# A change to a kernel

A Trainium2 kernel in Tile for eight cores. Each change is traced through the code before it is run; then its result is given, and at the end why.

## The inputs

From the reference program:

~~~python
D_MODEL = 1024
BATCH = 1
SEQ = 1024
DEPTH = 1
HEAD_DIM = 64
CONV_CH = 256
CONV_WIDTH = 31
N_Q_HEADS = 12
N_KV_HEADS = 4
Q_PER_KV = N_Q_HEADS // N_KV_HEADS
NSA_WIDTH = N_Q_HEADS * HEAD_DIM
MIX_WIDTH = CONV_CH + NSA_WIDTH
KV_WIDTH = N_KV_HEADS * HEAD_DIM
CMP_LEN = 32
CMP_STRIDE = 16
CMP_HIDDEN = 256
SEL_BLOCK = 64
SEL_TOPK = 8
WINDOW = 512
Q_BLOCK = 64
N_BRANCH = 3
FORCED_BONUS = 1000.0
D_FF = -(-8 * D_MODEL // (3 * 256)) * 256
IN_COLS = 2 * CONV_CH + NSA_WIDTH + 6 * KV_WIDTH + N_BRANCH * N_Q_HEADS
EPS = 1e-6
kernel_name = "hymba_conformer_nsa_alibi_trunk"
_drawn_inputs = setup_float32
def setup_float32(seed: int = 0) -> dict:
    key = jax.random.key(0)
    ks = jax.random.split(key, 20)
    f32 = jnp.float32
    def nrm(k, shape, scale):
        return jax.random.normal(k, shape, f32) * scale
    return {
        "x": nrm(ks[0], (BATCH, SEQ, D_MODEL), 1.0),
        "attn_norm": 1.0 + nrm(ks[1], (DEPTH, D_MODEL), 0.05),
        "w_in": nrm(ks[2], (DEPTH, D_MODEL, IN_COLS), D_MODEL ** -0.5),
        "conv_w": nrm(ks[3], (DEPTH, CONV_WIDTH, CONV_CH), CONV_WIDTH ** -0.5),
        "conv_b": nrm(ks[4], (DEPTH, CONV_CH), 0.01),
        "conv_ln_g": 1.0 + nrm(ks[5], (DEPTH, CONV_CH), 0.05),
        "conv_ln_b": nrm(ks[6], (DEPTH, CONV_CH), 0.01),
        "cmp_k_pe": nrm(ks[7], (DEPTH, CMP_LEN, HEAD_DIM), 0.1),
        "cmp_k_w1": nrm(ks[8], (DEPTH, CMP_LEN, HEAD_DIM, CMP_HIDDEN), (CMP_LEN * HEAD_DIM) ** -0.5),
        "cmp_k_w2": nrm(ks[9], (DEPTH, CMP_HIDDEN, HEAD_DIM), CMP_HIDDEN ** -0.5),
        "cmp_v_pe": nrm(ks[10], (DEPTH, CMP_LEN, HEAD_DIM), 0.1),
        "cmp_v_w1": nrm(ks[11], (DEPTH, CMP_LEN, HEAD_DIM, CMP_HIDDEN), (CMP_LEN * HEAD_DIM) ** -0.5),
        "cmp_v_w2": nrm(ks[12], (DEPTH, CMP_HIDDEN, HEAD_DIM), CMP_HIDDEN ** -0.5),
        "w_out": nrm(ks[13], (DEPTH, MIX_WIDTH, D_MODEL), MIX_WIDTH ** -0.5),
        "ffn_norm": 1.0 + nrm(ks[14], (DEPTH, D_MODEL), 0.05),
        "w_gate_up": nrm(ks[15], (DEPTH, D_MODEL, 2 * D_FF), D_MODEL ** -0.5),
        "w_down": nrm(ks[16], (DEPTH, D_FF, D_MODEL), D_FF ** -0.5),
        "final_norm": 1.0 + nrm(ks[17], (D_MODEL,), 0.05),
    }
def setup_float32(seed=0):
    import zlib
    import numpy as np
    out = dict(_drawn_inputs(seed))
    spreads = {}
    factors = {'conv_b': 8.0,
     'conv_ln_g': 2.922,
     'conv_ln_b': 21.595,
     'cmp_k_pe': 38.743,
     'cmp_v_pe': 2.899}
    for name, (base, spread) in spreads.items():
        noise = np.random.default_rng([zlib.crc32(name.encode()), seed]).standard_normal(out[name].shape)
        drawn = base * np.exp(spread * noise) if base else spread * noise
        out[name] = jnp.asarray(drawn.astype(out[name].dtype))
    for name, factor in factors.items():
        out[name] = (out[name] * factor).astype(out[name].dtype)
    return out
def setup_inputs():
    return {k: jnp.asarray(v).astype(jnp.bfloat16) for k, v in setup_float32(0).items()}
~~~

## The kernel

This version passes the check below. Lines that stand in the diff are not repeated here, as marked.

~~~python
import math
import numpy as np
import ml_dtypes
from concourse import mybir
import concourse.bass as bass
A = mybir.AluOpType
AF = mybir.ActivationFunctionType
AX = mybir.AxisListType
BF = mybir.dt.bfloat16
F32 = mybir.dt.float32
P = 128
D = 1024
DFF = 2816
NEG = -1e30
G8 = [list(range(8))]
NHC = 22
NCH = 11
def input_shard_spec():
    return {
        "cmp_k_w1": (None, None, None, "hbm"),
        "cmp_v_w1": (None, None, None, "hbm"),
        "cmp_k_w2": (None, "hbm", None),
        "cmp_v_w2": (None, "hbm", None),
    }
def _slopes():
    def p2(m):
        s = 2.0 ** (-8.0 / m)
        return [s ** (i + 1) for i in range(m)]
    return np.asarray(p2(8) + p2(16)[0::2][:4], dtype=np.float32)
def _bf(a):
    return np.ascontiguousarray(np.asarray(a, dtype=np.float32).astype(ml_dtypes.bfloat16))
def _tables():
    sl = _slopes().reshape(4, 3)
    hi = sl.astype(ml_dtypes.bfloat16).astype(np.float32)
    lo = sl - hi
    tq = np.zeros((4, 16, 4, 3, 128), np.float32)
# ... lines 37 to 43 stand in the diff
            kt = a - 1 + h
            if kt >= 0:
                for b in range(2):
                    tk[h, 2 * kt + b, a, :, b * 64:(b + 1) * 64] = 1.0
            else:
                tk[h, 20, a] = NEG
            tk[h, 16, a] = 128.0 * kt
            tk[h, 17, a] = 128.0 * kt
# ... lines 52 to 58 stand in the diff
    q = np.arange(128)[:, None]
    k = np.arange(128)[None, :]
    caus = np.where(k <= q, 0.0, NEG)
    edge = np.where(k > q, 0.0, NEG)
    t128 = np.zeros((128, 128 + 256 + 768), np.float32)
    t128[:, :128] = np.eye(128)
    t128[:, 128:256] = caus
    t128[:, 256:384] = edge
    t128[:, 384:768] = np.tile(caus.T, (1, 3))
    t128[:, 768:] = np.tile(edge.T, (1, 3))
    th = np.zeros((2, 128, 4 * 64 + 2 * 16), np.float32)
    n = np.arange(64)[None, :]
    jb = np.arange(16)[None, :]
    for h in range(2):
        for i in range(4):
            t = 128 * (h + 2 * i) + np.arange(128)[:, None]
            th[h, :, i * 64:(i + 1) * 64] = np.where((16 * n + 31 <= t) & (n < 63), 0.0, NEG)
            if i >= 2:
                cur = t // 64
                f = np.where((jb == 0) | (jb == cur) | (jb == cur - 1), 1000.0, 0.0)
                f = np.where(jb <= cur, f, NEG)
# ... lines 80 to 86 stand in the diff
    out = outs[0]
    T = {k: nc.inline_tensor(v, name="tbl_" + k) for k, v in _tables().items()}
    V, S, PE, SY, GP = nc.vector, nc.scalar, nc.tensor, nc.sync, nc.gpsimd
    sy_pid = SY.partition_id()
    sy_half = sy_pid % 2
    sy_g = (sy_pid >> 1).with_bounds(min_val=0, max_val=3)
    v_pid = V.partition_id()
    v_half = v_pid % 2
    v_g2 = (v_pid >> 1).with_bounds(min_val=0, max_val=3) * 2
    x2d = ins["x"][0]
    win = ins["w_in"][0]
    from contextlib import ExitStack
    es = ExitStack()
    with es:
        cst = es.enter_context(tc.sbuf_pool(name="cst", bufs=1))
        ps = es.enter_context(tc.psum_pool(name="ps", bufs=1))
        def s1(shape, dt=F32):
            return ps.tile(shape, dt, name="s1", tag="s1", bufs=2, padded_shape=None)
        def s2(shape, dt=F32):
            return ps.tile(shape, dt, name="s2", tag="s2", bufs=2)
        def trp(shape, dt=BF):
            return ps.tile(shape, dt, name="trp", tag="trp", bufs=1)
# ... lines 109 to 118 stand in the diff
        th = cst.tile([P, 288], BF, name="th")
        ident = t128[:, 0:128]
        mQ = t128[:, 128:384].rearrange("p (m k) -> p m k", m=2)
        mT = t128[:, 384:1152].rearrange("p (m k) -> p m k", m=2)
        xo = cst.tile([P, D], BF, name="xo")
        colsrc = cst.tile([114, 128], BF, name="colsrc")
        cols = cst.tile([P, 114], F32, name="cols")
        mixT = cst.tile([P, 8, 128], BF, name="mixT")
        gfin = cst.tile([P, D], BF, name="gfin")
        p1 = tc.sbuf_pool(name="p1", bufs=1)
        p1p = p1.__enter__()
        xh = p1p.tile([32, D], BF, name="xh")
        wA = p1p.tile([P, 8, 512], BF, name="wA")
        w1 = p1p.tile([P, 2, 16, 128], BF, name="w1")
        wB = p1p.tile([P, 8, 512], BF, name="wB")
        wQ = p1p.tile([P, 8, 768], BF, name="wQ")
        wV = p1p.tile([P, 8, 548], BF, name="wV")
        wC = p1p.tile([P, 8, 512], BF, name="wC")
        w2 = p1p.tile([P, 2, 64], BF, name="w2")
# ... lines 138 to 157 stand in the diff
        for i, nm in enumerate(("cmp_k_w2", "cmp_v_w2")):
            SY.dma_start(out=w2[:, i], in_=ins[nm][0])
        wload(wB[:, :, 0:256], 1792, 2048)
        wload(wB[:, :, 256:512], 2304, 2560)
        for kk in range(4):
            SY.dma_start(out=wQ[:, kk * 2:kk * 2 + 2],
                         in_=win[kk * 256:(kk + 1) * 256, 512:1280].rearrange("(k p) f -> p k f", p=P))
        wload(wV[:, :, 0:256], 2048, 2304)
        wload(wV[:, :, 256:548], 2560, 2852)
# ... lines 167 to 177 stand in the diff
        for kk in range(2):
            SY.dma_start(out=wC[:, kk * 4:kk * 4 + 4],
                         in_=win[kk * 512:(kk + 1) * 512, 0:512].rearrange("(k p) f -> p k f", p=P))
        later = []
        for kk in range(4):
            later.append(SY.dma_start(out=wout[:, 2 * kk:2 * kk + 2],
                                      in_=ins["w_out"][0][kk * 256:(kk + 1) * 256].rearrange("(k p) f -> p k f", p=P)))
        later.append(SY.dma_start(out=gfin[:], in_=ins["final_norm"][None, :].to_broadcast([P, D])))
        def wgu_load(t, c):
            for u in range(2):
                later.append(SY.dma_start(out=t[:, :, u],
                             in_=ins["w_gate_up"][0][:, u * DFF + c * 256:u * DFF + (c + 1) * 256]
                             .rearrange("(k p) f -> p k f", p=P)))
        for c in range(NA):
            wgu_load(wguA[c], c)
        def dep(after, before, why):
            tc.add_manual_dep(after.ins, before.ins.name,
# ... lines 195 to 208 stand in the diff
        h = p1p.tile([P, D], BF, name="h")
        hh = p1p.tile([32, D], BF, name="hh")
        hT = p1p.tile([P, 8, 160], BF, name="hT")
        S.activation(sq[:], xo[:], AF.Square, accum_out=ss[:, 0:1])
        rstd_of(rs[:, 0:1], ss[:, 0:1], P, 1.0 / D)
        V.tensor_scalar(h[:], xo[:], rs[:, 0:1], None, A.mult)
        tp = trp([P, 114])
        PE.transpose(tp[:], colsrc[:], ident[0:114, 0:114])
        V.tensor_copy(cols[:], tp[:])
        tp = trp([P, 8, 128])
        for k in range(8):
            PE.transpose(tp[:, k], h[:, k * 128:(k + 1) * 128], ident)
        V.tensor_tensor(hT[:, :, 32:160], tp[:], cols[:, 0:8].unsqueeze(2).to_broadcast([P, 8, 128]), A.mult)
        def hTo(k):
            return hT[:, k, 32:160]
        sC = p1p.tile([P, 8, 2, 64], BF, name="sC")
        sK = p1p.tile([64, 8, 2, 128], BF, name="sK")
        sQ = p1p.tile([64, 8, 3, 128], BF, name="sQ")
        sV = p1p.tile([P, 8, 137], BF, name="sV")
        rC = p1p.tile([P, 2, 8, 64], BF, name="rC")
        rK = p1p.tile([64, 9, 2, 128], BF, name="rK")
        rQ = p1p.tile([64, 8, 3, 128], BF, name="rQ")
        rV = p1p.tile([P, 9, 137], BF, name="rV")
        GP.memset(rK[:, 0:1], 0.0)
        GP.memset(rV[:, 0:1], 0.0)
        def a2a(dst, src, pat, stream, **kw):
            with tc.collective(replica_groups=G8, shared_outs=[dst], sems=1, stream=stream) as cc:
                (recv,) = cc.sems
                inc = cc.remote_dma_broadcast_einops(dst, src, remote_sem=recv, **{kw.get("kind", "rearrange"): pat})
                cc.wait_inc(recv, inc, acquire=[dst])
        pc = s1([P, 4, 128])
        for t in range(4):
            for k in range(8):
                PE.matmul(pc[:, t], wA[:, k, t * 128:(t + 1) * 128], hTo(k), start=(k == 0), stop=(k == 7))
        sCv = sC[:].rearrange("p (t g h) k u -> p t g h k u", t=2, g=2)
        pcv = pc[:].rearrange("p (k t) (u two) -> p k t u two", k=2, two=2)
        n = 0
        for kind in range(2):
            for gh in range(2):
                for par in range(2):
                    src = pcv[gh * 64:(gh + 1) * 64, kind, :, :, par].unsqueeze(2).to_broadcast([64, 2, 2, 64])
                    dst = sCv[par * 64:(par + 1) * 64, :, gh, :, kind, :]
                    if n % 2 == 0:
                        V.tensor_copy(dst, src)
                    else:
                        S.copy(dst, src)
                    n += 1
        a2a(rC[:], sC[:], "R p S k u -> S p k R u", "c")
        pk = s1([P, 4, 128])
        for t in range(4):
            for k in range(8):
                PE.matmul(pk[:, t], wB[:, k, t * 128:(t + 1) * 128], hTo(k), start=(k == 0), stop=(k == 7))
        sKv = sK[:].rearrange("p (t g h) b u -> p t g h b u", t=2, g=2)
        pkv = pk[:].rearrange("p (b t) u -> p b t u", b=2)
        n = 0
        for b in range(2):
            for gh in range(2):
                src = pkv[gh * 64:(gh + 1) * 64, b].unsqueeze(2).to_broadcast([64, 2, 2, 128])
                dst = sKv[:, :, gh, :, b, :]
                if n % 2 == 0:
                    V.tensor_copy(dst, src)
                else:
                    S.copy(dst, src)
                n += 1
        a2a(rK[:, 1:9], sK[:], "R p S b u -> S p R b u", "k")
        pq = s2([P, 6, 128])
        for t in range(6):
            for k in range(8):
                PE.matmul(pq[:, t], wQ[:, k, t * 128:(t + 1) * 128], hTo(k), start=(k == 0), stop=(k == 7))
        sQv = sQ[:].rearrange("p (g h) r u -> p g h r u", h=2)
        for hd in range(12):
            src = pq[(hd % 2) * 64:(hd % 2) * 64 + 64, hd // 2].unsqueeze(1).to_broadcast([64, 2, 128])
            dst = sQv[:, hd // 3, :, hd % 3, :]
            if hd % 2 == 0:
                V.tensor_scalar(dst, src, 0.125, None, A.mult)
# ... lines 284 to 289 stand in the diff
            PE.matmul(pv_[:], hTo(k), wV[:, k, 0:512], start=(k == 0), stop=(k == 7))
        for k in range(8):
            PE.matmul(pg[:], hTo(k), wV[:, k, 512:548], start=(k == 0), stop=(k == 7))
        sVv = sV[:].rearrange("p (g h) f -> p g h f", h=2)
        for b in range(2):
            src = pv_[:, b * 256:(b + 1) * 256].rearrange("p (g f) -> p g f", g=4).unsqueeze(2).to_broadcast([P, 4, 2, 64])
            (V.tensor_copy if b == 0 else S.copy)(sVv[:, :, :, b * 64:(b + 1) * 64], src)
# ... lines 297 to 354 stand in the diff
        GP.memset(ss[:, 1:2], 1.0)
        S.activation(sq[0:32], xh[:], AF.Square, accum_out=ss[0:32, 1:2])
        rstd_of(rs[0:32, 1:2], ss[0:32, 1:2], 32, 1.0 / D)
        V.tensor_scalar(hh[:], xh[:], rs[0:32, 1:2], hm[:, 0:1], A.mult, A.mult)
        tp = trp([P, 8, 32])
        for k in range(8):
            PE.transpose(tp[:, k], hh[:, k * 128:(k + 1) * 128], ident[0:32, 0:32])
        V.tensor_tensor(hT[:, :, 0:32], tp[:], cols[:, 0:8].unsqueeze(2).to_broadcast([P, 8, 32]), A.mult)
        yT = p1p.tile([P, 2, 160], BF, name="yT")
        ev = p1p.tile([P, 2, 160], F32, name="ev")
        pu = s1([P, 2, 160])
        pw = s1([P, 2, 160])
        for t in range(4):
# ... lines 368 to 377 stand in the diff
            for k in range(31):
                PE.matmul(o_, yT[:, ct, 2 + k:130 + k], diag[:, ct, k], start=(k == 0), stop=False)
            PE.matmul(o_, onesr[:], cb[:, ct * 128:(ct + 1) * 128], start=False, stop=True)
        bst = p1p.tile([P, 6], F32, name="bst")
        mv = p1p.tile([P, 2], F32, name="mv")
        crs = p1p.tile([P, 1], F32, name="crs")
        V.bn_stats(bst[:], pcv_[:])
        V.bn_aggr(mv[:], bst[:])
        rstd_of(crs[:], mv[:, 1:2], P, 1.0)
        yn = p1p.tile([P, 256], BF, name="yn")
        V.tensor_scalar(yn[:], pcv_[:], mv[:, 0:1], crs[:, 0:1], A.subtract, A.mult)
# ... lines 389 to 402 stand in the diff
                        rKC[:, bass.ds(v_g2 + 1, 1), 64:128].rearrange("p a f -> p (a f)"), A.add)
        p1.__exit__(None, None, None)
        for x in later:
            dep(x, last_al, "bulk loads after the first exchanges")
        p2p = es.enter_context(tc.sbuf_pool(name="p2", bufs=1, reuse_waits="tile"))
        wdn = p2p.tile([P, NHC, 1024], BF, name="wdn")
        wguB = [p2p.tile([P, 8, 2, 256], BF, name=f"wgu{c}") for c in range(NA, NCH)]
        wgu = wguA + wguB
        atc = tc.sbuf_pool(name="at", bufs=1)
        at = atc.__enter__()
        NB = 7
        for c in range(NA, NB):
            wgu_load(wgu[c], c)
        later.clear()
        for c in range(NB, NCH):
            wgu_load(wgu[c], c)
        for c in range(11):
            later.append(SY.dma_start(out=wdn[:, 2 * c:2 * c + 2],
                         in_=ins["w_down"][0][c * 256:(c + 1) * 256, :].rearrange("(k p) f -> p k f", p=P)))
        acc = at.tile([P, 4, 192], F32, name="acc")
        sO = at.tile([P, 8, 192], BF, name="sO")
        pT = {}
        def tiles_of(br, i):
            return list(range(0 if br == 0 else max(0, 2 * i - 3), 2 * i + 2))
        def pass1(br, i):
            tl = tiles_of(br, i)
            nchk = (len(tl) + 3) // 4
            mx = at.tile([P, 3, 2], F32, name="mx", tag="mx", bufs=3)
            for r in range(3):
                for c in range(nchk):
                    sub = tl[c * 4:c * 4 + 4]
                    pt = s1([P, 512])
# ... lines 435 to 446 stand in the diff
                m1 = m1[:]
            else:
                m1 = mx[:, :, 0]
# ... lines 450 to 473 stand in the diff
            tl = tiles_of(br, i)
            pt_ = pT[(br, i)]
            po = ps.tile([P, 3, 65], F32, name="po", tag="po", bufs=1)
            for r in range(3):
# ... lines 478 to 483 stand in the diff
            dst = acc[:, i].rearrange("p (r f) -> p r f", r=3)
            if br == 1:
                V.tensor_tensor(dst, po[:, :, 0:64], cf[:].unsqueeze(2).to_broadcast([P, 3, 64]), A.mult)
            else:
                tmp = at.tile([P, 192], F32, name="tmpo", tag="tmpo", bufs=2)
                V.tensor_tensor(tmp[:].rearrange("p (r f) -> p r f", r=3), po[:, :, 0:64],
                                cf[:].unsqueeze(2).to_broadcast([P, 3, 64]), A.mult)
                sOv = sO[:].rearrange("p (i h) f -> p i h f", h=2)
                GP.tensor_tensor(sOv[:, i, 0], tmp[:], acc[:, i], A.add)
                GP.tensor_copy(sOv[:, i, 1], sOv[:, i, 0])
        def cmp_scores():
            sc = s2([P, 2, 512])
# ... lines 496 to 502 stand in the diff
            scv = sc[:, :, 0:384].rearrange("p a (b n) -> p a b n", n=64)
            cm = at.tile([P, 12], F32, name="cm")
            cmv = cm[:].rearrange("p (a b) -> p a b", a=2)
            V.tensor_reduce(cmv, scv, AX.X, A.max)
            V.tensor_scalar(cm[:], cm[:], -1e20, None, A.max)
            pcs = at.tile([P, 12, 64], F32, name="pcs")
            pcsv = pcs[:].rearrange("p (a b) n -> p a b n", a=2)
            V.tensor_tensor(pcsv, scv, cmv.unsqueeze(3).to_broadcast([P, 2, 6, 64]), A.subtract)
            S.activation(pcs[:], pcs[:], AF.Exp)
            cs = at.tile([P, 12], F32, name="cs")
            V.tensor_reduce(cs[:], pcs[:], AX.X, A.add)
            V.tensor_scalar(cs[:], cs[:], 1e-30, None, A.max)
            V.reciprocal(cs[:], cs[:])
            V.tensor_tensor(pcs[:], pcs[:], cs[:].unsqueeze(2).to_broadcast([P, 12, 64]), A.mult)
            pcb = at.tile([P, 12, 64], BF, name="pcb")
            GP.tensor_copy(pcb[:], pcs[:])
            pv4 = pcs[:].rearrange("p (i r) n -> p i r n", r=3)
            ph = at.tile([P, 2, 64], F32, name="ph")
            V.tensor_tensor(ph[:], pv4[:, 2:4, 0], pv4[:, 2:4, 1], A.add)
            V.tensor_tensor(ph[:], ph[:], pv4[:, 2:4, 2], A.add)
            imp = at.tile([P, 2, 16], F32, name="imp")
            V.tensor_reduce(imp[:], ph[:].rearrange("p i (j e) -> p i j e", e=4), AX.X, A.add)
            V.tensor_tensor(imp[:, :, 1:16], imp[:, :, 1:16], ph[:, :, 3:60:4], A.add)
            V.tensor_tensor(imp[:], imp[:], th[:, 256:288].rearrange("p (i j) -> p i j", i=2), A.add)
            t8 = at.tile([P, 2, 8], F32, name="t8")
            rep = at.tile([P, 2, 16], F32, name="rep")
            sb = at.tile([P, 2, 16], BF, name="sb")
            for i in range(2):
                V.max(t8[:, i], imp[:, i])
                V.match_replace(rep[:, i], t8[:, i], imp[:, i], -3e30)
            V.tensor_tensor(rep[:], rep[:], imp[:], A.is_equal)
            V.tensor_scalar(sb[:], rep[:], NEG, None, A.mult)
            tp = trp([16, 2, 128])
            for i in range(2):
                PE.transpose(tp[:, i], sb[:, i], ident)
            for i in range(2):
                V.tensor_copy(qa[0][64:80, 2 + i], tp[:, i].unsqueeze(1).to_broadcast([16, 3, 128]))
            return pcb
        def cmp_pv(pcb):
            pcT = at.tile([64, 12, 128], BF, name="pcT")
            for hf in range(2):
                tp = trp([64, 6, 128])
                for z in range(6):
                    PE.transpose(tp[:, z], pcb[:, hf * 6 + z], ident)
                V.tensor_copy(pcT[:, hf * 6:hf * 6 + 6], tp[:])
            for i in range(4):
                po = ps.tile([P, 3, 64], F32, name="po", tag="po", bufs=1)
                for r in range(3):
                    PE.matmul(po[:, r], pcT[:, i * 3 + r], vc[:], start=True, stop=True)
                tmp = at.tile([P, 192], F32, name="tmpo", tag="tmpo", bufs=2)
# ... lines 553 to 569 stand in the diff
        at = es.enter_context(tc.sbuf_pool(name="ff", bufs=1, reuse_waits="tile"))
        oc = at.tile([P, 4, 192], BF, name="oc")
        ocp = V.tensor_copy(oc[:], rO[:].rearrange("p (g h) f -> p g h f", h=2)[:, :, bass.ds(v_half, 1), :]
                      .rearrange("p g h f -> p (g h) f"))
        for x in later:
            dep(x, ocp, "rest of the weights after the exchange")
        ocf = oc[:].rearrange("p g f -> p (g f)")
        tp = trp([P, 6, 128])
        for t in range(6):
            PE.transpose(tp[:, t], ocf[:, t * 128:(t + 1) * 128], ident)
        V.tensor_copy(mixT[:, 2:8], tp[:])
        px = s2([P, 2, 512])
        for f in range(2):
            for k in range(8):
                PE.matmul(px[:, f], mixT[:, k], wout[:, k, f * 512:(f + 1) * 512], start=(k == 0), stop=(k == 7))
        x2 = at.tile([P, D], F32, name="x2")
        V.tensor_tensor(x2[:], px[:].rearrange("p a b -> p (a b)"), xo[:], A.add)
        sq2 = at.tile([P, D], BF, name="sq2")
        fs = at.tile([P, 2], F32, name="fs")
        frs = at.tile([P, 2], F32, name="frs")
        S.activation(sq2[:], x2[:], AF.Square, accum_out=fs[:, 0:1])
        rstd_of(frs[:, 0:1], fs[:, 0:1], P, 1.0 / D)
        h2 = at.tile([P, D], BF, name="h2")
        V.tensor_scalar(h2[:], x2[:], frs[:, 0:1], None, A.mult)
        h2T = at.tile([P, 8, 128], BF, name="h2T")
        tp = trp([P, 8, 128])
        for k in range(8):
            PE.transpose(tp[:, k], h2[:, k * 128:(k + 1) * 128], ident)
        V.tensor_tensor(h2T[:], tp[:], cols[:, 8:16].unsqueeze(2).to_broadcast([P, 8, 128]), A.mult)
        act = at.tile([P, NHC, 128], BF, name="act")
        for c in range(NCH):
            pgu = s1([P, 2, 2, 128])
            for u in range(2):
                for z in range(2):
                    for k in range(8):
                        PE.matmul(pgu[:, u, z], wgu[c][:, k, u, z * 128:(z + 1) * 128], h2T[:, k],
                                  start=(k == 0), stop=(k == 7))
            sg = at.tile([P, 2, 128], F32, name="sg", tag="sg", bufs=2)
            S.activation(sg[:], pgu[:, 0], AF.Silu)
            V.tensor_tensor(act[:, 2 * c:2 * c + 2], pgu[:, 1], sg[:], A.mult)
        pd = s2([P, 2, 512])
        for k in range(NHC):
            for f in range(2):
                PE.matmul(pd[:, f], act[:, k], wdn[:, k, f * 512:(f + 1) * 512], start=(k == 0), stop=(k == NHC - 1))
        x3 = at.tile([P, D], F32, name="x3")
        V.tensor_tensor(x3[:], pd[:].rearrange("p a b -> p (a b)"), x2[:], A.add)
        S.activation(sq2[:], x3[:], AF.Square, accum_out=fs[:, 1:2])
        rstd_of(frs[:, 1:2], fs[:, 1:2], P, 1.0 / D)
        yo = at.tile([P, D], BF, name="yo")
        V.scalar_tensor_tensor(yo[:], x3[:], frs[:, 1:2], gfin[:], A.mult, A.mult)
        rY = cst.tile([P, 8, D], BF, name="rY", tag="wout")
        a2a(rY[:], yo[:], "R p f -> S p R f", "y", kind="repeat")
        SY.dma_start(out=out[0].rearrange("(r p) f -> p r f", p=P), in_=rY[:])
~~~

## The check

Each version is built for the chip and then run in the instruction-level simulator with its race detector on. The run must end, and the outputs must be finite and agree with the reference within bounds. A version can fail by a data race, a semaphore race, a deadlock, NaN or inf, wrong values, a read of memory that it has not written, or a refusal by the build. The simulator fills memory that was never written with NaN and refuses most reads of bytes that still belong to an earlier tile. Tile gives a tile its slot at its first write; tiles of one tag take their slots in the order in which the code first writes them, while other ready work may be reordered; a deadlock over slots is found when the kernel is built.

## Change 1, to the kernel above

~~~diff
--- before.py
+++ after.py
@@ -37,7 +37,7 @@
     for r, v in enumerate((hi, lo, hi, lo)):
         tq[:, r] = v[:, None, :, None]
     tq[:, 4] = 1.0
-    tk = np.zeros((2, 34, 8, 2, 128), np.float32)
+    tk = np.zeros((2, 64, 8, 2, 128), np.float32)
     j = np.arange(128)
     for h in range(2):
         for a in range(8):
@@ -52,7 +52,7 @@
             tk[h, 18, a] = j
             tk[h, 19, a] = j
     tk[:, 32:34] = 1.0
-    tkc = np.zeros((32, 64), np.float32)
+    tkc = np.zeros((64, 64), np.float32)
     tkc[16] = 16.0 * np.arange(64)
     tkc[17] = tkc[16]
     tkc[20, 63] = NEG
@@ -80,7 +80,7 @@
                 th[h, :, 256 + (i - 2) * 16:256 + (i - 1) * 16] = f
     hm = np.ones((8, 32, 1), np.float32)
     hm[0] = 0.0
-    return dict(tq=_bf(tq.reshape(4, 16, 1536)), tk=_bf(tk.reshape(2, 34, 2048)), tkc=_bf(tkc),
+    return dict(tq=_bf(tq.reshape(4, 16, 1536)), tk=_bf(tk.reshape(2, 64, 2048)), tkc=_bf(tkc),
                 t128=_bf(t128), th=_bf(th), hm=hm)
 def kernel(tc, ins, outs):
     nc = tc.nc
@@ -109,10 +109,10 @@
         wout = cst.tile([P, 8, 1024], BF, name="wout", tag="wout")
         NA = 4
         wguA = [cst.tile([P, 8, 2, 256], BF, name=f"wgu{c}") for c in range(NA)]
-        kaug = cst.tile([98, 8, 2, 128], BF, name="kaug")
+        kaug = cst.tile([P, 8, 2, 128], BF, name="kaug")
         vaug = cst.tile([P, 8, 2, 65], BF, name="vaug")
-        qa = [cst.tile([98, 4, 3, 128], BF, name=f"qa{b}") for b in range(2)]
-        kcaug = cst.tile([96, 64], BF, name="kcaug")
+        qa = [cst.tile([P, 4, 3, 128], BF, name=f"qa{b}") for b in range(2)]
+        kcaug = cst.tile([P, 64], BF, name="kcaug")
         vc = cst.tile([64, 64], BF, name="vc")
         gates = cst.tile([P, 4, 9], F32, name="gates")
         t128 = cst.tile([P, 1152], BF, name="t128")
@@ -138,20 +138,23 @@
         hm = p1p.tile([32, 1], F32, name="hm")
         cb = p1p.tile([1, 256], BF, name="cb")
         onesr = p1p.tile([1, 128], BF, name="onesr")
+        GP.memset(qa[0][64:128], 0.0)
+        GP.memset(qa[1][64:128], 0.0)
         def wload(dst, c0, c1, engine=SY):
             engine.dma_start(out=dst, in_=win[:, c0:c1].rearrange("(k p) f -> p k f", p=P))
-        SY.dma_start(out=xo[:], in_=x2d[bass.ds(sy_pid * 128, 128), :])
+        a_pid = S.partition_id()
+        S.dma_start(out=xo[:], in_=x2d[bass.ds(a_pid * 128, 128), :])
         S.dma_start(out=t128[:, 0:128], in_=T["t128"][:, 0:128])
-        S.dma_start(out=colsrc[52:114], in_=ins["conv_w"][0].rearrange("k (c f) -> (k c) f", f=128))
         S.dma_start(out=colsrc[0:8], in_=ins["attn_norm"][0].rearrange("(a b) -> a b", b=128))
-        S.dma_start(out=colsrc[8:16], in_=ins["ffn_norm"][0].rearrange("(a b) -> a b", b=128))
-        S.dma_start(out=colsrc[16:18], in_=ins["conv_ln_g"][0].rearrange("(a b) -> a b", b=128))
-        S.dma_start(out=colsrc[18:20], in_=ins["conv_ln_b"][0].rearrange("(a b) -> a b", b=128))
-        S.dma_start(out=colsrc[20:36], in_=ins["cmp_k_pe"][0].rearrange("(a l) d -> a (l d)", l=2))
-        S.dma_start(out=colsrc[36:52], in_=ins["cmp_v_pe"][0].rearrange("(a l) d -> a (l d)", l=2))
-        for kk in range(2):
-            SY.dma_start(out=wA[:, kk * 4:kk * 4 + 4],
-                         in_=win[kk * 512:(kk + 1) * 512, 1280:1792].rearrange("(k p) f -> p k f", p=P))
+        GP.dma_start(out=colsrc[52:114], in_=ins["conv_w"][0].rearrange("k (c f) -> (k c) f", f=128))
+        GP.dma_start(out=colsrc[8:16], in_=ins["ffn_norm"][0].rearrange("(a b) -> a b", b=128))
+        GP.dma_start(out=colsrc[16:18], in_=ins["conv_ln_g"][0].rearrange("(a b) -> a b", b=128))
+        GP.dma_start(out=colsrc[18:20], in_=ins["conv_ln_b"][0].rearrange("(a b) -> a b", b=128))
+        GP.dma_start(out=colsrc[20:36], in_=ins["cmp_k_pe"][0].rearrange("(a l) d -> a (l d)", l=2))
+        GP.dma_start(out=colsrc[36:52], in_=ins["cmp_v_pe"][0].rearrange("(a l) d -> a (l d)", l=2))
+        for kk in range(4):
+            SY.dma_start(out=wA[:, kk * 2:kk * 2 + 2],
+                         in_=win[kk * 256:(kk + 1) * 256, 1280:1792].rearrange("(k p) f -> p k f", p=P))
         for i, nm in enumerate(("cmp_k_w1", "cmp_v_w1")):
             SY.dma_start(out=w1[:, i],
                          in_=ins[nm][0].rearrange("(j two) d h -> (two d) j h", two=2))
@@ -167,11 +170,11 @@
         for b in range(2):
             SY.dma_start(out=qa[b][80:96].rearrange("p a b c -> p (a b c)"),
                          in_=T["tq"][bass.ds(sy_g, 1)].rearrange("a p f -> (a p) f"))
-        SY.dma_start(out=kaug[64:98].rearrange("p a b c -> p (a b c)"),
+        SY.dma_start(out=kaug[64:128].rearrange("p a b c -> p (a b c)"),
                      in_=T["tk"][bass.ds(sy_half, 1)].rearrange("a p f -> (a p) f"))
         SY.dma_start(out=t128[:, 128:], in_=T["t128"][:, 128:])
         SY.dma_start(out=th[:], in_=T["th"][bass.ds(sy_half, 1)].rearrange("a p f -> (a p) f"))
-        SY.dma_start(out=kcaug[64:96], in_=T["tkc"][:, :])
+        SY.dma_start(out=kcaug[64:128], in_=T["tkc"][:, :])
         SY.dma_start(out=xh[:], in_=x2d[bass.ds((sy_pid * 128 + 992) % 1024, 32), :])
         SY.dma_start(out=hm[:], in_=T["hm"][bass.ds(sy_pid, 1)].rearrange("a p o -> (a p) o"))
         SY.dma_start(out=cb[:], in_=ins["conv_b"][:, :])
@@ -195,14 +198,19 @@
                               mybir.DependencyInfo(mybir.DependencyClass.Sync, mybir.DependencyReason.DATA), reason=why)
         GP.memset(onesr[:], 1.0)
         GP.memset(vaug[:, :, :, 64:65], 1.0)
-        GP.memset(qa[0][64:80], 0.0)
-        GP.memset(qa[1][64:80], 0.0)
         GP.memset(vc[:], 0.0)
         GP.memset(kcaug[0:64], 0.0)
+        I32 = mybir.dt.int32
         def rstd_of(dst, ss, n, scale):
-            V.tensor_scalar(dst, ss, scale, 1e-6, A.mult, A.add)
-            S.activation(dst, dst, AF.Ln)
-            S.activation(dst, dst, AF.Exp, scale=-0.5)
+            w = cst.tile([P, 4], F32, name="nw", tag="nw", bufs=2)
+            a_, t_ = w[0:n, 0:1], w[0:n, 1:2]
+            V.tensor_scalar(a_, ss, scale, 1e-6, A.mult, A.add)
+            V.tensor_scalar(t_.bitcast(I32), a_.bitcast(I32), 1, None, A.logical_shift_right)
+            V.tensor_scalar(dst.bitcast(I32), t_.bitcast(I32), -1, 0x5F3759DF, A.mult, A.add)
+            for _ in range(3):
+                V.scalar_tensor_tensor(t_, dst, dst, a_, A.mult, A.mult)
+                V.tensor_scalar(t_, t_, -0.5, 1.5, A.mult, A.add)
+                V.tensor_tensor(dst, dst, t_, A.mult)
         sq = p1p.tile([P, D], BF, name="sq")
         ss = p1p.tile([P, 2], F32, name="ss")
         rs = p1p.tile([P, 2], F32, name="rs")
@@ -284,6 +292,41 @@
             else:
                 S.activation(dst, src, AF.Copy, scale=0.125)
         a2a(rQ[:], sQ[:], "R p S r u -> S p R r u", "q")
+        colsb = p1p.tile([P, 32], BF, name="colsb")
+        V.tensor_copy(colsb[:], cols[:, 20:52])
+        ppe = s1([P, 2])
+        for kind in range(2):
+            for j in range(16):
+                PE.matmul(ppe[:, kind:kind + 1], w1[:, kind, j], colsb[:, kind * 16 + j:kind * 16 + j + 1],
+                          start=(j == 0), stop=(j == 15))
+        pcol = p1p.tile([P, 2], F32, name="pcol")
+        npcol = p1p.tile([P, 2], F32, name="npcol")
+        V.tensor_copy(pcol[:], ppe[:])
+        V.tensor_scalar(npcol[:], ppe[:], 0.5, None, A.mult)
+        pH = s1([P, 2, 64])
+        for kind in range(2):
+            rv = rC[:, kind].rearrange("p r u -> p (r u)").rearrange("p (n e) -> p e n", e=8)
+            flat = rC[:, kind].rearrange("p r u -> p (r u)")
+            for j in range(16):
+                rhs = flat[:, j:j + 62 * 8 + 1:8]
+                PE.matmul(pH[:, kind, 0:63], w1[:, kind, j], rhs, start=(j == 0), stop=(j == 15))
+        eh = p1p.tile([P, 2, 64], F32, name="eh")
+        hs = p1p.tile([P, 2, 64], BF, name="hs")
+        for kind in range(2):
+            S.activation(eh[:, kind, 0:63], pH[:, kind, 0:63], AF.Tanh, scale=0.5, bias=npcol[:, kind:kind + 1])
+        hp = p1p.tile([P, 2, 64], F32, name="hp")
+        for kind in range(2):
+            V.tensor_scalar(hp[:, kind, 0:63], pH[:, kind, 0:63], pcol[:, kind:kind + 1], 0.5, A.add, A.mult)
+        V.scalar_tensor_tensor(hs[:, :, 0:63], eh[:, :, 0:63], 1.0, hp[:, :, 0:63], A.add, A.mult)
+        sKC = p1p.tile([64, 128], F32, name="sKC")
+        rKC = p1p.tile([64, 8, 128], F32, name="rKC")
+        GP.memset(sKC[:], 0.0)
+        pkc = s1([64, 2, 64])
+        PE.matmul(pkc[:, 0, 0:63], w2[:, 0], hs[:, 0, 0:63], start=True, stop=True)
+        PE.matmul(pkc[0:63, 1, :], hs[:, 1, 0:63], w2[:, 1], start=True, stop=True)
+        V.tensor_copy(sKC[:, 0:63], pkc[:, 0, 0:63])
+        V.tensor_copy(sKC[0:63, 64:128], pkc[0:63, 1, :])
+        a2a(rKC[:], sKC[:], "R p f -> S p R f", "kc", kind="repeat")
         pv_ = s1([P, 512])
         pg = s1([P, 36])
         for k in range(8):
@@ -297,58 +340,10 @@
         V.tensor_copy(sVv[:, :, :, 128:137],
                       pg[:].rearrange("p (g f) -> p g f", g=4).unsqueeze(2).to_broadcast([P, 4, 2, 9]))
         a2a(rV[:, 1:9], sV[:], "R p S f -> S p R f", "v")
-        colsb = p1p.tile([P, 32], BF, name="colsb")
-        V.tensor_copy(colsb[:], cols[:, 20:52])
-        ppe = s1([P, 2])
-        for kind in range(2):
-            for j in range(16):
-                PE.matmul(ppe[:, kind:kind + 1], w1[:, kind, j], colsb[:, kind * 16 + j:kind * 16 + j + 1],
-                          start=(j == 0), stop=(j == 15))
-        pcol = p1p.tile([P, 2], F32, name="pcol")
-        npcol = p1p.tile([P, 2], F32, name="npcol")
-        V.tensor_copy(pcol[:], ppe[:])
-        V.tensor_scalar(npcol[:], ppe[:], -1.0, None, A.mult)
-        pH = s1([P, 2, 64])
-        for kind in range(2):
-            rv = rC[:, kind].rearrange("p r u -> p (r u)").rearrange("p (n e) -> p e n", e=8)
-            flat = rC[:, kind].rearrange("p r u -> p (r u)")
-            for j in range(16):
-                rhs = flat[:, j:j + 62 * 8 + 1:8]
-                PE.matmul(pH[:, kind, 0:63], w1[:, kind, j], rhs, start=(j == 0), stop=(j == 15))
-        eh = p1p.tile([P, 2, 64], F32, name="eh")
-        hs = p1p.tile([P, 2, 64], BF, name="hs")
-        for kind in range(2):
-            S.activation(eh[:, kind, 0:63], pH[:, kind, 0:63], AF.Exp, scale=-1.0, bias=npcol[:, kind:kind + 1])
-        V.tensor_scalar(eh[:, :, 0:63], eh[:, :, 0:63], 1.0, None, A.add)
-        V.reciprocal(eh[:, :, 0:63], eh[:, :, 0:63])
-        for kind in range(2):
-            V.scalar_tensor_tensor(hs[:, kind, 0:63], pH[:, kind, 0:63], pcol[:, kind:kind + 1], eh[:, kind, 0:63],
-                                   A.add, A.mult)
-        sKC = p1p.tile([64, 128], F32, name="sKC")
-        rKC = p1p.tile([64, 8, 128], F32, name="rKC")
-        GP.memset(sKC[:], 0.0)
-        pkc = s1([64, 2, 64])
-        PE.matmul(pkc[:, 0, 0:63], w2[:, 0], hs[:, 0, 0:63], start=True, stop=True)
-        PE.matmul(pkc[0:63, 1, :], hs[:, 1, 0:63], w2[:, 1], start=True, stop=True)
-        V.tensor_copy(sKC[:, 0:63], pkc[:, 0, 0:63])
-        V.tensor_copy(sKC[0:63, 64:128], pkc[0:63, 1, :])
-        a2a(rKC[:], sKC[:], "R p f -> S p R f", "kc", kind="repeat")
-        for b in range(2):
-            V.tensor_copy(qa[b][0:64].rearrange("p i r u -> p i (r u)"),
-                          rQ[:].rearrange("p (i h) r u -> p i h (r u)", h=2)[:, :, bass.ds(v_half, 1), :]
-                          .rearrange("p i h f -> p (i h) f"))
-        V.tensor_copy(kaug[0:64].rearrange("p a b c -> p a (b c)"),
-                      rK[:].rearrange("p a b c -> p a (b c)")[:, bass.ds(v_half, 8), :])
-        for b in range(2):
-            last_al = V.tensor_copy(vaug[:, :, b, 0:64], rV[:, bass.ds(v_half, 8), b * 64:(b + 1) * 64])
-        V.tensor_copy(gates[:], rV[:, 1:9, 128:137].rearrange("p (i h) f -> p i h f", h=2)[:, :, bass.ds(v_half, 1), :]
-                      .rearrange("p i h f -> p (i h) f"))
-        S.activation(gates[:], gates[:], AF.Exp, scale=-1.0)
-        V.tensor_scalar(gates[:], gates[:], 1.0, None, A.add)
-        V.reciprocal(gates[:], gates[:])
-        gv = gates[:].rearrange("p i (r b) -> p i r b", b=3)
         diag = p1p.tile([P, 2, 31, 128], BF, name="diag")
-        cwv = cols[:, 52:114].rearrange("p (k c) -> p c k", c=2)
+        cwh = p1p.tile([P, 62], F32, name="cwh")
+        V.tensor_scalar(cwh[:], cols[:, 52:114], 0.5, None, A.mult)
+        cwv = cwh[:].rearrange("p (k c) -> p c k", c=2)
         for ct in range(2):
             for k in range(31):
                 V.tensor_scalar(diag[:, ct, k], ident, cwv[:, ct, k:k + 1], None, A.mult)
@@ -368,10 +363,8 @@
             dst = pu if t < 2 else pw
             for k in range(8):
                 PE.matmul(dst[:, t % 2], wC[:, k, t * 128:(t + 1) * 128], hT[:, k, :], start=(k == 0), stop=(k == 7))
-        S.activation(ev[:], pw[:], AF.Exp, scale=-1.0)
-        V.tensor_scalar(ev[:], ev[:], 1.0, None, A.add)
-        V.reciprocal(ev[:], ev[:])
-        V.tensor_tensor(yT[:], pu[:], ev[:], A.mult)
+        S.activation(ev[:], pw[:], AF.Tanh, scale=0.5)
+        V.scalar_tensor_tensor(yT[:], ev[:], 1.0, pu[:], A.add, A.mult)
         pcv_ = s1([P, 256])
         for ct in range(2):
             o_ = pcv_[:, ct * 128:(ct + 1) * 128]
@@ -389,14 +382,27 @@
         tp = trp([P, 2, 128])
         for ct in range(2):
             PE.transpose(tp[:, ct], yn[:, ct * 128:(ct + 1) * 128], ident)
+        lnh = p1p.tile([P, 4], F32, name="lnh")
+        V.tensor_scalar(lnh[:], cols[:, 16:20], 0.5, None, A.mult)
         yl = p1p.tile([P, 2, 128], F32, name="yl")
         ye = p1p.tile([P, 2, 128], F32, name="ye")
         for ct in range(2):
-            V.tensor_scalar(yl[:, ct], tp[:, ct], cols[:, 16 + ct:17 + ct], cols[:, 18 + ct:19 + ct], A.mult, A.add)
-        S.activation(ye[:], yl[:], AF.Exp, scale=-1.0)
-        V.tensor_scalar(ye[:], ye[:], 1.0, None, A.add)
-        V.reciprocal(ye[:], ye[:])
-        V.tensor_tensor(mixT[:, 0:2], yl[:], ye[:], A.mult)
+            V.tensor_scalar(yl[:, ct], tp[:, ct], lnh[:, ct:ct + 1], lnh[:, 2 + ct:3 + ct], A.mult, A.add)
+        S.activation(ye[:], yl[:], AF.Tanh)
+        V.scalar_tensor_tensor(mixT[:, 0:2], ye[:], 1.0, yl[:], A.add, A.mult)
+        for b in range(2):
+            V.tensor_copy(qa[b][0:64].rearrange("p i r u -> p i (r u)"),
+                          rQ[:].rearrange("p (i h) r u -> p i h (r u)", h=2)[:, :, bass.ds(v_half, 1), :]
+                          .rearrange("p i h f -> p (i h) f"))
+        V.tensor_copy(kaug[0:64].rearrange("p a b c -> p a (b c)"),
+                      rK[:].rearrange("p a b c -> p a (b c)")[:, bass.ds(v_half, 8), :])
+        for b in range(2):
+            last_al = V.tensor_copy(vaug[:, :, b, 0:64], rV[:, bass.ds(v_half, 8), b * 64:(b + 1) * 64])
+        V.tensor_copy(gates[:], rV[:, 1:9, 128:137].rearrange("p (i h) f -> p i h f", h=2)[:, :, bass.ds(v_half, 1), :]
+                      .rearrange("p i h f -> p (i h) f"))
+        S.activation(gates[:], gates[:], AF.Tanh, scale=0.5)
+        V.tensor_scalar(gates[:], gates[:], 0.5, 0.5, A.mult, A.add)
+        gv = gates[:].rearrange("p i (r b) -> p i r b", b=3)
         V.tensor_tensor(kcaug[0:64, 0:63], rKC[:, bass.ds(v_g2, 1), 0:63].rearrange("p a f -> p (a f)"),
                         rKC[:, bass.ds(v_g2 + 1, 1), 0:63].rearrange("p a f -> p (a f)"), A.add)
         V.tensor_tensor(vc[:], rKC[:, bass.ds(v_g2, 1), 64:128].rearrange("p a f -> p (a f)"),
@@ -435,12 +441,13 @@
                     w = len(sub) * 128
                     masks = [(2 * i + 1, 0)] + ([(2 * i - 3, 1)] if br == 1 and 2 * i - 3 >= 0 else [])
                     masks = [(a, m) for a, m in masks if a in sub]
-                    PE.matmul(pt[:, 0:w], qa[br][0:96, i, r], kaug[0:96, sub[0]:sub[-1] + 1, br],
+                    PE.matmul(pt[:, 0:w], qa[br][:, i, r], kaug[:, sub[0]:sub[-1] + 1, br],
                               start=True, stop=(not masks))
                     for mi, (a, m) in enumerate(masks):
                         o0 = (a - sub[0]) * 128
                         PE.matmul(pt[:, o0:o0 + 128], ident, mQ[:, m], start=False, stop=(mi == len(masks) - 1))
                     V.tensor_reduce(mx[:, r, c:c + 1], pt[:, 0:w], AX.X, A.max)
+                    yield
             if nchk == 2:
                 m1 = at.tile([P, 3], F32, name="m1", tag="m1", bufs=2)
                 V.tensor_tensor(m1[:], mx[:, :, 0], mx[:, :, 1], A.max)
@@ -450,24 +457,26 @@
             nm = at.tile([P, 3, 2], BF, name="nm", tag="nm", bufs=2)
             V.tensor_scalar(nm[:, :, 0], m1, -1.0, None, A.mult)
             V.scalar_tensor_tensor(nm[:, :, 1], m1, -1.0, nm[:, :, 0], A.mult, A.subtract)
+            yield
             tp = trp([2, 3, 128])
             for r in range(3):
                 PE.transpose(tp[:, r], nm[:, r], ident)
             S.copy(qa[br][96:98, i], tp[:])
         def pass2(br, i):
             tl = tiles_of(br, i)
-            pt_ = at.tile([P, 8, 384], BF, name="pT", tag="pT", bufs=2)
+            pt_ = at.tile([P, 8, 384], BF, name="pT", tag="pT", bufs=3)
             pT[(br, i)] = pt_
             for c in range(0, len(tl), 2):
                 sub = tl[c:c + 2]
                 p2_ = s2([P, 2, 512])
                 for z, a in enumerate(sub):
                     m = 0 if a == 2 * i + 1 else (1 if br == 1 and a == 2 * i - 3 else None)
-                    PE.matmul(p2_[:, z, 0:384], kaug[0:98, a, br], qa[br][0:98, i].rearrange("p r u -> p (r u)"),
+                    PE.matmul(p2_[:, z, 0:384], kaug[:, a, br], qa[br][:, i].rearrange("p r u -> p (r u)"),
                               start=True, stop=(m is None))
                     if m is not None:
                         PE.matmul(p2_[:, z, 0:384], ident, mT[:, m], start=False, stop=True)
                 S.activation(pt_[:, c:c + len(sub)], p2_[:, 0:len(sub), 0:384], AF.Exp)
+                yield
         def gate_bc(i, b):
             return gv[:, i, :, b]
         def pv(br, i):
@@ -478,6 +487,7 @@
                 for z, a in enumerate(tl):
                     PE.matmul(po[:, r], pt_[:, z, r * 128:(r + 1) * 128], vaug[:, a, br],
                               start=(z == 0), stop=(z == len(tl) - 1))
+                yield
             cf = at.tile([P, 3], F32, name="cf", tag="cf", bufs=2)
             V.reciprocal(cf[:], po[:, :, 64])
             V.tensor_tensor(cf[:], cf[:], gate_bc(i, 1 if br == 0 else 2), A.mult)
@@ -496,7 +506,7 @@
             for i in range(4):
                 o0 = (i % 2) * 192
                 for r in range(3):
-                    PE.matmul(sc[:, i // 2, o0 + r * 64:o0 + (r + 1) * 64], qa[1][0:96, i, r], kcaug[:],
+                    PE.matmul(sc[:, i // 2, o0 + r * 64:o0 + (r + 1) * 64], qa[1][:, i, r], kcaug[:],
                               start=True, stop=False)
                     PE.matmul(sc[:, i // 2, o0 + r * 64:o0 + (r + 1) * 64], ident, th[:, i * 64:(i + 1) * 64],
                               start=False, stop=True)
@@ -553,17 +563,25 @@
                 V.tensor_tensor(tmp[:].rearrange("p (r f) -> p r f", r=3), po[:],
                                 gate_bc(i, 0).unsqueeze(2).to_broadcast([P, 3, 64]), A.mult)
                 GP.tensor_tensor(acc[:, i], acc[:, i], tmp[:], A.add)
-        units = [(1, 0), (1, 1), (1, 2), (1, 3), (0, 0), (0, 1), (0, 2), (0, 3)]
-        pass1(*units[0])
-        for ui, u in enumerate(units):
+        units = [(1, 1), (1, 2), (1, 3), (1, 0), (0, 0), (0, 1), (0, 2), (0, 3)]
+        def weave(*gens):
+            gens = [g for g in gens if g is not None]
+            while gens:
+                for g in list(gens):
+                    try:
+                        next(g)
+                    except StopIteration:
+                        gens.remove(g)
+        U = len(units)
+        weave(pass1(*units[0]))
+        for ui in range(U + 1):
             if ui == 1:
                 pcb = cmp_scores()
-            if ui == 4:
+            if ui == 5:
                 cmp_pv(pcb)
-            if ui + 1 < len(units):
-                pass1(*units[ui + 1])
-            pass2(*u)
-            pv(*u)
+            weave(pass1(*units[ui + 1]) if ui + 1 < U else None,
+                  pass2(*units[ui]) if ui < U else None,
+                  pv(*units[ui - 1]) if ui >= 1 else None)
         rO = cst.tile([P, 8, 192], BF, name="rO")
         a2a(rO[:], sO[:], "R p S f -> S p R f", "o")
         atc.__exit__(None, None, None)
~~~

### Trace

1. The diff, in order.
- Tables: `tk` grows from 34 to 64 rows and `tkc` from 32 to 64, zero filled.
- `kaug`, `qa`, `kcaug` become 128 partitions.
- `qa[b][64:128]` is zeroed early. Loads of `xo` and `colsrc` move to S and GP. `wA` is loaded in four pieces.
- `rstd_of` becomes an integer seed plus Newton, with tag `nw`, two slots in `cst`.
- The compression block moves ahead of the V exchange. Every hand-built sigmoid becomes Tanh.
- The `qa`/`kaug`/`vaug`/`gates` copies, with `last_al`, move behind the convolution.
- `pass1`, `pass2`, `pv` become generators, woven. `pT` gets three slots, `units` is reordered, and matmuls contract 128 rows.

2. Are rows 98..127 written, and are the added products zero? `kaug[64:128]` takes 64 rows of `tk`; `tk[:, 32:34] = 1.0` lands on partitions 96 and 97, and table rows 34..63 are zero. `qa[b][64:128]` is memset to 0.0, then 80:96 is loaded. The memset precedes the overlapping load in code, so Tile orders the two. Partitions 0:64 come from `rQ` and `rK`. Rows 98..127 contribute 0×0.

3. Row 96 in `pass1`: it now multiplies `kaug` 1.0 by `qa[br][96:98, i]`. Does an old shift get in? Each (br, i) occurs once in `units`, and `S.copy(qa[br][96:98, i], tp[:])` follows that unit's own reads, so the zero is read. `pass2` of the same unit comes a weave later and reads the shift, as intended.

4. `cmp_scores` reads `qa[1][:, i, r]` at ui=1, after `pass1` of (1,1) and (1,2). Rows 96 and 97 are then finite for i=1,2 and zero for i=0,3. `kcaug[64:128]` comes from `tkc`, whose rows 32..63 are zero, so the product is 0. `kcaug[0:64]` column 63 keeps its memset 0.

5. Column loads: `colsrc` 0:8 on S; 8:16, 16:18, 18:20, 20:36, 36:52, 52:114 on GP. All 114 rows are covered before the transpose. These are plain copies without cast or transpose, legal on either path. `wA` pieces 0:2 to 6:8 cover all eight k against rows kk*256.

6. `rstd_of`: are seed and scalars sound? `w[0:n, 0:1]` and `w[0:n, 1:2]` are written before reading. The shift acts on raw bits; the Trainium skill's page on DVE scalar operands says logical shifts are exact there and an immediate is a raw pattern. How the builder encodes the literal 1 is not printed; the int32 views call for an integer. The multiply and add run in fp32: near 2^30 the rounding is about 64 units, a relative error near 2^-17, far below the seed's own 3.4 %. The Newton step is t = y·y·a, t = 1.5 − 0.5t, y = y·t; errors go about 3e-2, 2e-3, 5e-6, then rounding. All operands start at partition 0, so no quadrant differs. Three calls before the FFN cycle two slots, each dead at its return.

7. Tanh algebra. Compression: `eh` = tanh(0.5·pH + 0.5·ppe), `hp` = 0.5(pH+pcol), and (eh+1)·hp is x·sigmoid(x). GLU: `yT` = (tanh+1)·pu is twice the gated value, and `cwh` halves the taps; the bias `cb` enters unscaled, which is right. Post-norm: `lnh` halves gain and shift, so `yl` = x/2 and (tanh(yl)+1)·yl is silu(x). Gates: 0.5·tanh(x/2)+0.5. The two-input ops have at most one PSUM operand (`pu`).

8. Moved compression block: does `s1`, with two slots, lock? The first writes run pc, pk, ppe, pH, pkc, pv_, pg, pu, pw, pcv_. Each is drained by V or S before the second one after it needs the slot: ppe by `pcol`/`npcol`, pH by `eh`/`hp`, pkc by the `sKC` copies. pH waits for the "c" exchange, whose sends from every core need only pc. No cycle follows. `hs` and `eh` are read only at 0:63.

9. `last_al` later: can the bulk loads waiting on it block what it needs? wC, xh, hm and cb are on SY before the `later` loads, and nothing in the convolution reads wout, gfin or wguA. `last_al` itself needs rV. The manual edges point one way.

10. Weave by hand. Before the loop: pass1(1,1). ui=0: pass1(1,2) with pass2(1,1). ui=1: `cmp_scores`, then pass1(1,3), pass2(1,2), pv(1,1). ui=4: pass1(0,1), pass2(0,0), pv(1,0). ui=5: `cmp_pv`, then pv(0,0). ui=8: pv(0,3) only. `pT[(br, i)]` is set one weave before `pv` fetches it. `acc` is written for all i by ui=1..4, before `cmp_pv` adds and before `pv(0,i)` reads. The block mask in `qa[0][64:80, 2:4]` is set at ui=1, while pass1(0,2) runs at ui=5.

11. Interleaved PSUM groups: a `start` clears the bits of a whole bank on the 32-partition quadrants its output touches, by the Trainium skill's PSUM page. `pt` fills one bank; `p2_` has one bank per z; `po` has three groups in its bank, but each r finishes before the yield. Other generators write other tags, hence other banks. The tags take 2+4+1+1 = 8 banks, unchanged. `tp` has no yield between its transposes and its copy.

12. Slots in the weave: `pT` has two tiles live and three slots; `po` is reopened only after the earlier pv ended; `mx`, `nm`, `cf` pass from one unit to the next in code order. `sc` is drained before the next `p2_`.

13. Space with the third `pT` slot, in bytes per partition. `cst`: wout 16384, wguA 32768, kaug 4096, vaug 2080, qa 6144, kcaug and vc 256, gates 160, t128 2304, th 576, xo 2048, colsrc 256, cols 480, mixT 2048, gfin 2048, rO 3072, nw 64: 74784. `p2`: 45056 + 57344 = 102400. `at`: acc and sO 6144, mx/m1/nm/cf 288, pT 18432, tmpo 1536, cm and cs 128, pcs 3072, pcb 1536, ph/imp/t8/rep/sb 896, pcT 3072: 35104. Total 212288. The Trainium skill's SBUF page gives about 208 KiB usable, about 212,800; about 500 remain. It fits, narrowly. Phase one, with p1 near 122 KiB, is smaller.

14. Weighing. No ordering, value or coverage fault was met. The riskiest new access is the 128-row read of `qa`, closed by `GP.memset(qa[0][64:128], 0.0)` and its twin together with the zero table rows. What remains is the narrow space sum and the integer literal in the shift. The forecast is a pass.

Verdict before the run: it passes the check (chance of passing: 82 in 100).

### Result

The version passed the check.

## Why change 1 passed

A near version read memory that it had not written, or went out of bounds:

~~~text
concourse.bass_interp.WorkerFailure: Worker process crashed during simulation: 1 (exit code 1), 2 (exit code 1), 3 (exit code 1), 4 (exit code 1), 5 (exit code 1), 6 (exit code 1), 7 (exit code 1), 8 (exit code 1)
Worker 1 raised RuntimeError: Attempt to read data for sbuf tensor acc_786 (id: 80) accessed memory that's potentially conflicting with
- diag_511 (line 343, id: 59)
(The other workers' errors are in this exception's `raised`, and on stderr.)
~~~

From that version to this one:

~~~diff
--- before.py
+++ after.py
@@ -139,4 +139,6 @@
         cb = p1p.tile([1, 256], BF, name="cb")
         onesr = p1p.tile([1, 128], BF, name="onesr")
+        GP.memset(qa[0][64:128], 0.0)
+        GP.memset(qa[1][64:128], 0.0)
         def wload(dst, c0, c1, engine=SY):
             engine.dma_start(out=dst, in_=win[:, c0:c1].rearrange("(k p) f -> p k f", p=P))
@@ -197,6 +199,4 @@
         GP.memset(onesr[:], 1.0)
         GP.memset(vaug[:, :, :, 64:65], 1.0)
-        GP.memset(qa[0][64:128], 0.0)
-        GP.memset(qa[1][64:128], 0.0)
         GP.memset(vc[:], 0.0)
         GP.memset(kcaug[0:64], 0.0)
@@ -578,5 +578,5 @@
             if ui == 1:
                 pcb = cmp_scores()
-            if ui == 4:
+            if ui == 5:
                 cmp_pv(pcb)
             weave(pass1(*units[ui + 1]) if ui + 1 < U else None,
~~~

The easiest place to break is `GP.tensor_tensor(acc[:, i], acc[:, i], tmp[:], A.add)` in `cmp_pv`, which over its loop reads all four slices of `acc`, slice 0 first. Only `pv(1, i)` writes a slice first.

The weave runs `pv(*units[ui - 1])`, one trip later than before. Window units (1,1), (1,2), (1,3), (1,0) therefore write at ui=1, 2, 3, 4. `cmp_pv` is called before its trip's weave, so `if ui == 5:` is the first trip at which `acc[:, 0]` exists.

The near version had `if ui == 4:`. There slices 1 to 3 were written, but `acc[:, 0]` still held `p1` bytes. That fits the message: a read of `acc_786` conflicting with `diag_511`. The message names no slice; slice 0 follows from the code. In the kernel before the change, `pv(*u)` ran in its own trip, so ui == 4 was late enough.

The near version also differs in `GP.memset(qa[0][64:128], 0.0)` and its twin: they stood after the load of `qa[b][80:96]` and, in code order, would have zeroed the table rows. The old `[64:80]` memsets did not overlap them. The run stopped with the `acc` error before any output was compared, so this effect does not show in it. The rule is the code's order plus the check's refusal of bytes of an earlier tile.

On a chip. No chip run of this version is shown, and a pass in the simulator leaves that open.

The trace in hindsight. The forecast was right. Step 10 decided it: "`acc` is written for all i by ui=1..4, before `cmp_pv` adds", which recounts correctly and is the near version's failing point. Step 2 closed the second risk with "The memset precedes the overlapping load in code". Step 14 named the 128-row read of `qa`, which that memset closes, as the riskiest new access, while the near version's run reported `acc`.

One number is false. Step 13 says "p1 near 122 KiB"; the printed tiles add up to 121,986 bytes per partition, or 122,240 with each tile padded to 32 bytes, near 119 KiB. Its second-phase sum recounts to 212288, with about 500 left.

The result settles the space doubt and, for the simulator, the shift literal that step 6 left open.

To carry over. When a software-pipelined loop delays a stage by a trip, recount the trip of every consumer keyed to the loop index against the last write of each slice it reads. When a memset is widened over rows that a DMA fills, check that it precedes that load in code.
